# A change to a kernel

A Trainium2 kernel in Tile. Each change is traced through the code before it is run; then its result is given, and at the end why.

## The inputs

From the reference program:

~~~python
D_MODEL = 2048
BATCH = 1
SEQ = 256
DEPTH = 1
CHUNK = 64
Q_BLOCK = 128
PLE_DIM = 256
EPS = 1e-6
DN_HEADS = 8
DN_HEAD_DIM = 128
DN_WIDTH = DN_HEADS * DN_HEAD_DIM
CONV_K = 4
MLA_HEADS = 8
MLA_NOPE = 128
MLA_ROPE = 64
MLA_V = 128
KV_RANK = 512
MLA_WIDTH = MLA_HEADS * MLA_V
ROPE_BASE = 10000.0
D_FF = 4 * D_MODEL
IN_SIZES = (DN_WIDTH, DN_WIDTH, DN_WIDTH, DN_WIDTH, DN_HEADS, DN_HEADS,
            MLA_HEADS * (MLA_NOPE + MLA_ROPE), KV_RANK, MLA_ROPE, D_MODEL, D_MODEL)
D_IN = sum(IN_SIZES)
D_MIX = D_MODEL
D_SSD = D_MIX // 2
SSD_HEAD_DIM = 64
SSD_HEADS = D_SSD // SSD_HEAD_DIM
SSD_GROUPS = 2
SSD_HEADS_PER_GROUP = SSD_HEADS // SSD_GROUPS
SSD_STATE = 128
SSD_CONV = 5
SSD_CHUNK = 128
SSD_CONV_DIM = D_SSD + 2 * SSD_GROUPS * SSD_STATE
D_POOL = D_MIX - D_SSD
POOL_WINDOWS = (2, 4, 8, 16)
POOL_GROUPS = len(POOL_WINDOWS)
POOL_GROUP_DIM = D_POOL // POOL_GROUPS
D_IN_PROJ = D_SSD + SSD_CONV_DIM + 2 * SSD_HEADS + D_POOL
D_FF_2 = 5632
FFN_CONV = 3
def setup_inputs(seed=0):
    out = dict(first_inputs(seed))
    for name, value in second_inputs(seed + 1).items():
        if name != "x":
            out[name + "_2"] = value
    return out
def setup_inputs(seed=0):
    import zlib
    import numpy as np
    out = dict(_drawn_inputs(seed))
    spreads = {}
    factors = {'mix_norm': 4.323,
     'dn_out_norm': 7.83,
     'ckv_norm': 8.0,
     'q_nope_norm': 8.0,
     'q_rope_norm': 8.0,
     'k_nope_norm': 8.0,
     'k_rope_norm': 8.0,
     'mlp_norm': 11.19,
     'ple_norm': 200.0,
     'mix_norm_pre_2': 107.637,
     'mix_norm_post_2': 200.0,
     'ssd_conv_b_2': 200.0,
     'ssd_d_2': 200.0,
     'ssd_norm_2': 200.0,
     'ffn_norm_pre_2': 131.656,
     'ffn_norm_post_2': 200.0,
     'ffn_conv_b_2': 188.56,
     'ple_norm_pre_2': 200.0,
     'ple_norm_post_2': 200.0,
     'pool_scale_2': 4.958,
     'p': 8.0,
     'w_ple_gate': 8.0,
     'w_ple': 8.0,
     'ssd_a_log_2': 3.489}
    for name, (base, spread) in spreads.items():
        noise = np.random.default_rng([zlib.crc32(name.encode()), seed]).standard_normal(out[name].shape)
        drawn = base * np.exp(spread * noise) if base else spread * noise
        out[name] = __import__('jax').numpy.asarray(drawn.astype(out[name].dtype))
    for name, factor in factors.items():
        out[name] = (out[name] * factor).astype(out[name].dtype)
    return out
~~~

## The kernel

This version passes the check below. Parts that the changes do not touch are left out, as marked.

~~~python
import numpy as _np
import concourse.bass as bass
import concourse.tile as tile
from concourse import mybir
F32 = mybir.dt.float32
F32R = mybir.dt.float32r
I32 = mybir.dt.int32
AF = mybir.ActivationFunctionType
ALU = mybir.AluOpType
AX = mybir.AxisListType
PSUM = bass.MemoryType.PSUM
P = 128
T = 256
D = 2048
EPS = 1e-6
# ... lines 16 to 22 stand in the diff
MQ_COLS = [MQ0 + 192 * h + c for h in range(8) for c in range(128)] + [
    MQ0 + 192 * h + 128 + c for h in range(8) for c in range(64)]
KV_COLS = [256 * h + c for h in range(8) for c in range(128)] + [
    256 * h + 128 + c for h in range(8) for c in range(128)]
QKV_ORDER = [t * 8 + 2 * p + h2 for p in range(4) for h2 in range(2) for t in range(3)]
XBC_ORDER = [8, 9, 10, 11, 0, 1, 2, 3, 4, 5, 6, 7]
U_ORDER = [6, 7, 4, 5, 2, 3, 0, 1]
DTZ_COLS = list(range(2560, 2592)) + list(range(0, 1024))
NQ = 4
QK = 11
def pieces_as(nk, ncol, per_chunk, per_piece):
    out, k = [], 0
    while k < nk:
        c = min(per_chunk, nk - k)
        ps, j = [], 0
        while j < c:
            n = min(per_piece, c - j)
            ps.append(n)
            j += n
        out.append(ps)
        k += c
    return out
class Weights:
    def __init__(self):
        self.plan = []
        self.size = {}
        self.jobs = []
    def _chunk(self, name, src, ncols, pieces, width):
        off = self.size.get(name, 0)
        self.plan.append((name, off, ncols, [n * width for n in pieces], pieces))
        self.size[name] = off + P * ncols
        self.jobs.append((name, src))
    def as_group(self, name, cols, k0, nk, per_chunk=4, per_piece=2):
        ncol = len(cols)
        k = k0
        for ps in pieces_as(nk, ncol, per_chunk, per_piece):
            n = sum(ps)
            self._chunk(name, ("as", k, n, cols), n * ncol, ps, ncol)
            k += n
# ... lines 62 to 66 left out
    def ws_tile(self, name, c0, k0, nk):
        for k in range(k0, k0 + nk, 16):
            n = min(16, k0 + nk - k)
            ps = [min(8, n - j) for j in range(0, n, 8)]
            self._chunk(name, ("as", k, n, range(c0, c0 + P)), n * P, ps, P)
def make_plan():
# ... lines 73 to 80 left out
        w.ws_tile("w_in", f * P, 0, 16)
    for n in range(4):
        w.as_group("w_in", range(GA0 + n * 512, GA0 + n * 512 + 512), 0, 16)
    for n in range(3):
        w.as_group("w_in", MQ_COLS[n * 512:(n + 1) * 512], 0, 16)
    for n in range(4):
        w.as_group("w_branch_a", range(n * 512, n * 512 + 512), 0, 8)
    for n in range(4):
        w.as_group("w_in", range(GB0 + n * 512, GB0 + n * 512 + 512), 0, 16)
        w.as_group("w_branch_b", range(n * 512, n * 512 + 512), 0, 8)
    for n in range(4):
        w.as_group("w_out", range(n * 512, n * 512 + 512), 0, 16)
    for q in range(4):
        for f in range(16):
            w.ws_tile("w_mlp_up", (q * 16 + f) * P, 0, 16)
        for n in range(4):
            w.as_group("w_mlp_down", range(n * 512, n * 512 + 512), q * 16, 16)
    for n in range(4):
        w.as_group("w_ple", range(n * 512, n * 512 + 512), 0, 2)
        w.as_group("w_ple_gate", range(n * 512, n * 512 + 512), 0, 16)
    for i in XBC_ORDER[:4]:
        w.ws_tile("w_in_2", 1024 + i * P, 0, 16)
    for n in range(3):
        w.as_group("w_in_2", DTZ_COLS[n * 352:(n + 1) * 352], 0, 16, 4, 2)
    for i in XBC_ORDER[4:]:
        w.ws_tile("w_in_2", 1024 + i * P, 0, 16)
    for i in U_ORDER:
# ... lines 108 to 117 stand in the diff
        for f in range(QK):
            w.ws_tile("w_ffn_up_2", (q * QK + f) * P, 0, 16)
            w.ws_tile("w_ffn_up_2", 5632 + (q * QK + f) * P, 0, 16)
        for n in range(4):
            w.as_group("w_ffn_down_2", range(n * 512, n * 512 + 512), q * QK, QK)
    for n in range(2, 4):
        w.as_group("w_ple_2", range(n * 512, n * 512 + 512), 0, 2)
    for n in range(4):
        w.as_group("w_ple_gate_2", range(n * 512, n * 512 + 512), 0, 16)
    w.again(4)
    return w
SMALL = [("g_mix", 16), ("g_mlp", 16), ("g_ple", 16), ("g_mix2", 16), ("g_ffn2", 16), ("g_ple2", 16),
         ("ckvn", 4), ("dnn", 1), ("qnn", 1), ("knn", 1), ("ssdn", 8), ("pscale", 8), ("convw", 96),
         ("dtb", 8), ("alog", 8), ("qrn", 64), ("krn", 64), ("sconvw", 60), ("sconvb", 12),
         ("fconvw", 132), ("fconvb", 44), ("sdtb", 32), ("salog", 32), ("sd", 16), ("inv", 32)]
SM_OFF, _o = {}, 0
for _n, _w in SMALL:
    SM_OFF[_n] = (_o, _w)
    _o += _w
SM_W = _o
CR = ["ui", "slow", "sup", "ones"]
CM = ["ident", "ones", "ui", "li", "sup", "slow", "nm1", "m2", "m4", "m8", "m16", "m32", "m64"]
def const_masks():
    i = _np.arange(P)[:, None]
    j = _np.arange(P)[None, :]
    def lev(s):
        return (i // (2 * s) == j // (2 * s)) & ((i // s) % 2 == 1) & ((j // s) % 2 == 0)
# ... lines 145 to 156 left out
class Act:
    def __init__(self, hi, lo):
        self.hi, self.lo = hi, lo
        self.jobs = {}
    def h(self, k):
        return self.hi[k // 2][:, (k % 2) * T:(k % 2) * T + T]
    def l(self, k):
        return self.lo[k // 2][:, (k % 2) * T:(k % 2) * T + T]
class Job:
    def __init__(self, gen, after):
        self.gen, self.after, self.done = gen, after, False
    def step(self):
        try:
            next(self.gen)
        except StopIteration:
            self.done = True
class Kernel:
    def __init__(self, nc, tc, A, out, plan, pools):
        self.nc, self.tc, self.A, self.out, self.plan = nc, tc, A, out, plan
        self.cpool, self.rpool, self.hlpool, self.spool, self.smpool, self.tpool, self.accp, self.msp = pools
        self.side = []
        self.width = 3
        self.dma_pos = self.split_pos = self.pos = 0
        self.raws, self.splits = {}, {}
        self.piece_list = []
        for ci, (_, _, _, widths, nks) in enumerate(plan):
            c = 0
# ... lines 184 to 191 stand in the diff
        return self.msp.tile([P, 512], F32, tag="ms", name=name)
    def acc(self, name="acc"):
        return self.accp.tile([P, 512], F32, tag="acc", name=name)
    def small(self, w, name):
        return self.smpool.tile([P, w], F32, tag=f"s{16 if w <= 16 else 64}", name=name)
    def keep(self, w, name):
        return self.cpool.tile([P, w], F32, tag=name, name=name)
    def sm(self, name, a=0, b=None):
        o, w = SM_OFF[name]
        return self.smalls[:, o + a:o + (w if b is None else b)]
    def cm(self, name):
        i = CM.index(name)
        return self.masks[:, i * P:(i + 1) * P]
    def cr(self, name):
        i = CR.index(name)
        return self.masks_r[:, i * P:(i + 1) * P]
    def mm_exact(self, o, mask, hi, lo, start=True, stop=True):
        self.nc.tensor.matmul(o, lhsT=self.cr(mask), rhs=hi, start=start, stop=False)
        self.nc.tensor.matmul(o, lhsT=self.cr(mask), rhs=lo, start=False, stop=stop)
    def split_small(self, src, w, name):
        hi = self.cpool.tile([P, w], F32R, tag=name + "h", name=name + "h")
        lo = self.cpool.tile([P, w], F32R, tag=name + "l", name=name + "l")
        self.nc.vector.tensor_copy(hi, src)
        self.nc.vector.tensor_tensor(out=lo, in0=src, in1=hi.bitcast(F32), op=ALU.subtract)
        return hi, lo
    def masked(self, name, mask, parts, cs, eng=None):
# ... lines 218 to 256 left out
    def take(self):
        self.ahead()
        r = self.splits.pop(self.pos)
        self.pos += 1
        return r
    def job(self, gen, after=()):
        j = Job(gen, [x for x in after if x is not None])
        self.side.append(j)
        return j
    def pump(self, width=None):
        n = 0
        for j in list(self.side):
            if n == (width or self.width):
                break
            if all(x.done for x in j.after):
                j.step()
                n += 1
                if j.done:
                    self.side.remove(j)
    def finish(self, *jobs):
        for j in jobs:
            if j is None or j.done:
                continue
            self.finish(*j.after)
            while not j.done:
                j.step()
            self.side.remove(j)
# ... lines 284 to 290 stand in the diff
        while k < nk:
            if at and at[0] == k:
# ... lines 293 to 304 stand in the diff
                    nc.tensor.matmul(o, lhsT=al, rhs=rh, start=False, stop=k == nk - 1)
                k += 1
            self.pump()
        for m in ms:
            evac(m, ps[m][:, :ncol])
    def mm3_ws(self, o, wh, wl, act, k, start, stop):
        mm = self.nc.tensor.matmul
        mm(o, lhsT=wh, rhs=act.h(k), start=start, stop=False)
        mm(o, lhsT=wh, rhs=act.l(k), start=False, stop=False)
        mm(o, lhsT=wl, rhs=act.h(k), start=False, stop=stop)
    def ws_tile(self, act, nk, evac):
        ps = self.acc()
        o = ps[:, :T]
        k = 0
        while k < nk:
            hi, lo, n = self.take()
            for kk in range(n):
                self.finish(act.jobs.get(k // 2))
                self.mm3_ws(o, hi[:, kk * P:(kk + 1) * P], lo[:, kk * P:(kk + 1) * P], act, k, k == 0, k == nk - 1)
                k += 1
            self.pump()
        evac(o)
    def tt(self, eng, out, a, b, op=ALU.mult):
        eng.tensor_tensor(out=out, in0=a, in1=b, op=op)
    def rsqrt(self, dst, ssq, scale, eps, w):
        V = self.nc.vector
        v = self.small(w, "rs_v")[:, :w]
# ... lines 332 to 365 left out
    def split_to(self, hi, lo, src, scale=None):
        nc = self.nc
        if scale is None:
# ... lines 369 to 374 left out
    def new_act(self, nk, name):
        n = (nk + 1) // 2
        return Act([self.slot(f"{name}h{i}", F32R) for i in range(n)],
                   [self.slot(f"{name}l{i}", F32R) for i in range(n)])
    def act_pair(self, act, kp, src, scale=None):
# ... lines 380 to 384 left out
        if scale is None:
# ... lines 386 to 390 left out
    def act_cols(self, act, res, n, g=None, wait=0):
        def one(kp, j):
            for _ in range(wait):
                yield
            self.act_pair(act, kp, lambda m, kk: res[m][n][:, (2 * j + kk) * P:(2 * j + kk + 1) * P],
                          None if g is None else lambda kk: self.sm(g, 2 * kp + kk, 2 * kp + kk + 1))
            yield
        for j in range(2):
            act.jobs[2 * n + j] = self.job(one(2 * n + j, j))
# ... lines 400 to 454 left out
    def gates(self, ba):
        nc, V = self.nc, self.nc.vector
        V4 = lambda t: t.rearrange("p (q m h) -> p q m h", q=4, m=2)
        self.beta = self.keep(16, "beta")
        self.gg = self.keep(16, "gg")
        self.egc = self.keep(16, "egc")
        self.ed = self.keep(16, "ed")
        self.be = self.keep(16, "be")
        for m in range(2):
            nc.scalar.activation(out=V4(self.beta)[:, :, m, :], in_=self.v3(ba[m][:, 64:72], 4), func=AF.Sigmoid)
            V.tensor_tensor(out=V4(self.gg)[:, :, m, :], in0=self.v3(ba[m][:, 72:80], 4),
                            in1=self.v3(self.sm("dtb"), 4), op=ALU.add)
        yield
        self.softplus(self.gg, 16)
        yield
        ea = self.small(8, "ea")[:, :8]
        nc.scalar.activation(out=ea, in_=self.sm("alog"), func=AF.Exp)
        for m in range(2):
            gv = V4(self.gg)[:, :, m, :]
            V.scalar_tensor_tensor(out=gv, in0=gv, scalar=-1.0, in1=self.v3(ea, 4), op0=ALU.mult, op1=ALU.mult)
        yield
        self.ggs = self.split_small(self.gg, 16, "gs")
        yield
        ps = self.ms("gc")
        nc.tensor.matmul(ps[:, 0:16], lhsT=self.cm("ui"), rhs=self.gg, start=True, stop=True)
        nc.tensor.matmul(ps[:, 16:32], lhsT=self.cm("slow"), rhs=self.gg, start=True, stop=True)
# ... lines 481 to 488 stand in the diff
        def evac(ps):
            w = self.sm("convw", f * 4, f * 4 + 4)
            y = self.tpool.tile([P, T], F32, tag="cv", name="cv")
            nc.scalar.activation(out=y, in_=ps, func=AF.Copy, scale=w[:, 3:4])
            for j in (1, 2, 3):
                nc.vector.scalar_tensor_tensor(out=y[:, j:], in0=ps[:, :T - j], scalar=w[:, 3 - j:4 - j],
                                               in1=y[:, j:], op0=ALU.mult, op1=ALU.add)
            nc.scalar.activation(out=dst[:, col:col + T], in_=y, func=AF.Silu)
        return evac
    def delta(self, p, qT, kT, vT, zs, oact):
        nc, V, G = self.nc, self.nc.vector, self.nc.gpsimd
        cm, bc, rep, v3 = self.cm, self.bc, self.rep, self.v3
        ident = cm("ident")
        u4 = lambda t, u: t[:, u * P:(u + 1) * P]
        fm = lambda t, u: t[:, (u % 2) * T + (u // 2) * P:(u % 2) * T + (u // 2 + 1) * P]
        cs = slice(p * 4, p * 4 + 4)
        beta, gg, egc, ed, be = (t[:, cs] for t in (self.beta, self.gg, self.egc, self.ed, self.be))
        def per(fn):
            for u in range(4):
                fn(u)
        r1 = self.masked("rhs1", "slow", self.ggs, cs)
        r2 = self.masked("rhs2", "ui", self.ggs, cs)
        yield
        yield
        sg = self.ms("sg")
        self.mm_exact(sg, "ui", *r1)
# ... lines 515 to 528 left out
        G.tensor_tensor(out=v3(mb, 4), in0=rep(cm("slow"), 4), in1=bc(beta, P), op=ALU.mult)
# ... lines 530 to 550 left out
        V.tensor_tensor(out=v3(vb, 4), in0=v3(pv, 4), in1=bc(beta, P), op=ALU.mult)
# ... lines 552 to 638 left out
        yield
    def cossin(self):
        nc, V = self.nc, self.nc.vector
        pos = self.cpool.tile([P, 2], I32, tag="pos", name="pos")
        nc.gpsimd.dma_start(out=pos, in_=self.A["pos"])
        pf = self.keep(2, "posf")
        with self.tc.issue_after(self.after_start.ins):
            V.tensor_copy(pf, pos)
        a = self.small(64, "ang")
        k = self.small(64, "angk")
        self.sin = self.keep(64, "sin")
        self.cos = self.keep(64, "cos")
        for m in range(2):
            V.tensor_scalar(out=a[:, m * 32:m * 32 + 32], in0=self.sm("inv"), scalar1=pf[:, m:m + 1], scalar2=None, op0=ALU.mult)
        yield
        V.tensor_scalar(out=k, in0=a, scalar1=float(1 / (2 * _np.pi)), scalar2=None, op0=ALU.mult)
        V.tensor_scalar(out=k, in0=k, scalar1=12582912.0, scalar2=None, op0=ALU.add)
        V.tensor_scalar(out=k, in0=k, scalar1=12582912.0, scalar2=None, op0=ALU.subtract)
        rest = _np.pi * 2
        for sh in (5, 12, 19, 26, None):
            c = rest if sh is None else float(_np.round(rest * 2.0 ** sh) / 2.0 ** sh)
            V.scalar_tensor_tensor(out=a, in0=k, scalar=-c, in1=a, op0=ALU.mult, op1=ALU.add)
            rest -= c
        lim = float(_np.nextafter(_np.float32(_np.pi), _np.float32(0)))
        V.tensor_scalar(out=a, in0=a, scalar1=lim, scalar2=-lim, op0=ALU.min, op1=ALU.max)
        yield
        nc.scalar.activation(out=self.sin, in_=a, func=AF.Sin)
# ... lines 666 to 673 stand in the diff
        s = src.rearrange("p (h c d) -> p h c d", h=nh, c=2)
        o = out.rearrange("p (h c d) -> p h c d", h=nh, c=2)
        cos = self.cos[:, m * 32:m * 32 + 32].unsqueeze(1).to_broadcast([P, nh, 32])
        sin = self.sin[:, m * 32:m * 32 + 32].unsqueeze(1).to_broadcast([P, nh, 32])
        t = self.tpool.tile([P, T], F32, tag="rope", name="ropet", bufs=2)[:, :nh * 32].rearrange("p (h d) -> p h d", h=nh)
        G.tensor_tensor(out=o[:, :, 0, :], in0=s[:, :, 0, :], in1=cos, op=ALU.mult)
        G.tensor_tensor(out=t, in0=s[:, :, 1, :], in1=sin, op=ALU.mult)
        G.tensor_tensor(out=o[:, :, 0, :], in0=o[:, :, 0, :], in1=t, op=ALU.subtract)
        t = self.tpool.tile([P, T], F32, tag="rope", name="ropet", bufs=2)[:, :nh * 32].rearrange("p (h d) -> p h d", h=nh)
        G.tensor_tensor(out=o[:, :, 1, :], in0=s[:, :, 1, :], in1=cos, op=ALU.mult)
        G.tensor_tensor(out=t, in0=s[:, :, 0, :], in1=sin, op=ALU.mult)
        G.tensor_tensor(out=o[:, :, 1, :], in0=o[:, :, 1, :], in1=t, op=ALU.add)
    def ckv(self, ba, bx, act):
        nc, V = self.nc, self.nc.vector
        st = self.small(4, "ckst")
        for m in range(2):
            self.square_sum(ba[m][:, 0:512], st[:, m:m + 1], 512)
            self.square_sum(bx[m][:, 0:64], st[:, 2 + m:3 + m], 64)
        self.rckv = self.keep(2, "rckv")
        rk = self.small(2, "rkr")
        self.rsqrt(self.rckv, st[:, 0:2], 1.0 / 512, EPS, 2)
        self.rsqrt(rk[:, 0:2], st[:, 2:4], 1.0 / 64, EPS, 2)
        yield
        for kp in range(2):
            self.act_pair(act, kp, lambda m, kk: ba[m][:, (2 * kp + kk) * P:(2 * kp + kk + 1) * P],
                          lambda kk: self.sm("ckvn", 2 * kp + kk, 2 * kp + kk + 1))
            yield
# ... lines 701 to 766 left out
    def attention(self, p, qn, kn, qr, vt, oact):
# ... lines 768 to 771 left out
        for m in range(2):
            nk = P * (m + 1)
            ps = self.ms("sc")
            for h in range(2):
                o = ps[:, h * nk:(h + 1) * nk]
                nc.tensor.matmul(o, lhsT=qn[:, h * T + m * P:h * T + (m + 1) * P], rhs=kn[:, h * T:h * T + nk], start=True, stop=False)
                nc.tensor.matmul(o, lhsT=qr[:, m * P:(m + 1) * P], rhs=self.krT[:, h * T:h * T + nk], start=False, stop=True)
            s3 = self.v3(ps[:, :2 * nk], 2)
            V.memset(s3[0:64, :, nk - 64:nk], NEG)
# ... lines 781 to 783 left out
            for h in range(2):
                nc.scalar.activation(out=Pm[m][:, h * nk:(h + 1) * nk], in_=ps[:, h * nk:(h + 1) * nk], func=AF.Exp,
                                     scale=scale, bias=mx[:, 2 + h:3 + h], accum_out=mx[:, 4 + h:5 + h])
            V.reciprocal(mx[:, 6:8], mx[:, 4:6])
            p3 = self.v3(Pm[m][:, :2 * nk], 2)
            G.tensor_tensor(out=p3, in0=p3, in1=self.bc(mx[:, 6:8], nk), op=ALU.mult)
# ... lines 790 to 810 left out
    def block1(self):
# ... lines 812 to 815 left out
        for n in range(2):
            def evac(m, ps, n=n):
# ... lines 818 to 822 left out
            self.as_group(xa, 16, 296, evac)
        for i, n in enumerate(CR):
            nc.gpsimd.tensor_copy(self.masks_r[:, i * P:(i + 1) * P], self.cm(n))
        jg = self.job(self.gates(bx))
        jc = self.job(self.cossin())
        ca = self.new_act(4, "ca")
        jkv = self.job(self.ckv(ba, bx, ca), [jc])
# ... lines 830 to 833 left out
        self.finish(jkv)
        for n in range(2):
# ... lines 836 to 840 left out
            jk.append(self.job(self.nope_T(src, outs, "knn", 2)))
# ... lines 842 to 847 left out
        for p in range(4):
# ... lines 849 to 852 left out
            jd.append(self.job(self.delta(p, *t3, zs, oa), [jg] + jd[-2:-1]))
            oa.jobs[p] = jd[-1]
# ... lines 855 to 858 left out
        for n in range(2):
# ... lines 860 to 863 left out
            jq.append(self.job(self.nope_T(src, outs, "qnn", 2)))
        src = [self.slot(f"qrs{m}") for m in range(2)]
        self.as_group(xa, 16, 512, lambda m, ps, src=src: S.activation(out=src[m], in_=ps, func=AF.Copy))
        qrT = [self.slot(f"qrT{j}") for j in range(2)]
        jr = self.job(self.rope_q(src, qrT), [jc])
        ob = self.new_act(8, "ob")
        for p in range(4):
            ob.jobs[p] = self.job(self.attention(p, qnT[p], knT[p], qrT[p // 2][:, (p % 2) * T:(p % 2) * T + T],
                                                 [vt[0][p // 2], vt[1][p // 2]], ob), [jq[p // 2], jk[p // 2], jr])
        for n in range(4):
            def evac(m, ps, n=n):
                V.tensor_tensor(out=ga[m][n], in0=ga[m][n], in1=ps, op=ALU.mult)
            self.as_group(oa, 8, 512, evac)
        ya = self.new_act(16, "ya")
        for n in range(4):
            gb = [self.slot(f"gb{m}") for m in range(2)]
            self.as_group(xa, 16, 512, lambda m, ps, gb=gb: S.activation(out=gb[m], in_=ps, func=AF.Sigmoid))
            def evac(m, ps, n=n, gb=gb):
                V.tensor_tensor(out=gb[m], in0=gb[m], in1=ps, op=ALU.mult)
                G.tensor_tensor(out=ga[m][n], in0=ga[m][n], in1=gb[m], op=ALU.add)
            self.as_group(ob, 8, 512, evac)
            self.act_cols(ya, ga, n, wait=1)
        self.xr = [[self.slot(f"xr{m}{n}") for n in range(4)] for m in range(2)]
        for n in range(4):
            for m in range(2):
                G.dma_start(out=self.xr[m][n], in_=self.A["x"][m * P:(m + 1) * P, n * 512:(n + 1) * 512])
        xr = self.xr
        parts = self.keep(8, "st1")
        ha = self.new_act(16, "ha")
        for n in range(4):
            def evac(m, ps, n=n):
                V.tensor_tensor(out=xr[m][n], in0=xr[m][n], in1=ps, op=ALU.add)
# ... lines 896 to 902 stand in the diff
        self.mlp(ha, r2)
        self.ple1()
    def mlp(self, ha, r2):
        nc, V, S = self.nc, self.nc.vector, self.nc.scalar
        xr = self.xr
        for q in range(4):
            hid = self.new_act(16, "hid")
            for f in range(16):
                def evac(ps, f=f):
                    t = self.tpool.tile([P, T], F32, tag="cv", name="relu")
                    S.activation(out=t, in_=ps, func=AF.Relu)
                    V.tensor_tensor(out=t, in0=t, in1=t, op=ALU.mult)
                    self.split_to(hid.h(f), hid.l(f), t)
                self.ws_tile(ha, 16, evac)
            if q == 3:
                self.pact = self.load_p("p")
                self.pa = self.new_act(16, "pla")
                self.parts = self.keep(8, "st2")
            for n in range(4):
                def evac(m, ps, n=n):
                    V.scalar_tensor_tensor(out=xr[m][n], in0=ps, scalar=r2[:, m:m + 1], in1=xr[m][n],
                                           op0=ALU.mult, op1=ALU.add)
                self.as_group(hid, 16, 512, evac)
# ... lines 926 to 932 stand in the diff
            self.nc.gpsimd.dma_start(out=pt[:, m * T:(m + 1) * T], in_=self.A[name][m * P:(m + 1) * P, :])
        a = self.new_act(2, name)
        def one():
            yield
            yield
            self.act_pair(a, 0, lambda m, kk: pt[:, m * T + kk * P:m * T + (kk + 1) * P])
            yield
        a.jobs[0] = self.job(one())
        return a
    def ple1(self):
        V, G, S = self.nc.vector, self.nc.gpsimd, self.nc.scalar
        xr = self.xr
        pact = self.pact
        r = self.rstd_from(self.parts, "rstd2")
        parts = self.keep(8, "st3")
        self.ia = self.new_act(16, "ia")
        for n in range(4):
            pw = [self.slot(f"pw{m}") for m in range(2)]
            self.as_group(pact, 2, 512, lambda m, ps: S.activation(out=pw[m], in_=ps, func=AF.Copy))
            def evac(m, ps):
                t = self.slot("sg")
                S.activation(out=t, in_=ps, func=AF.Sigmoid, scale=r[:, m:m + 1])
                V.tensor_tensor(out=t, in0=t, in1=pw[m], op=ALU.mult)
                V.tensor_tensor(out=xr[m][n], in0=xr[m][n], in1=t, op=ALU.add)
# ... lines 957 to 963 stand in the diff
        h = taps // 2
        self.nc.scalar.activation(out=y, in_=x, func=AF.Identity, scale=w[:, h:h + 1], bias=b)
        for j in range(taps):
            d = j - h
            if d < 0:
                V.scalar_tensor_tensor(out=y[:, -d:], in0=x[:, :T + d], scalar=w[:, j:j + 1], in1=y[:, -d:],
                                       op0=ALU.mult, op1=ALU.add)
            elif d > 0:
                V.scalar_tensor_tensor(out=y[:, :T - d], in0=x[:, d:], scalar=w[:, j:j + 1], in1=y[:, :T - d],
                                       op0=ALU.mult, op1=ALU.add)
    def xbc_evac(self, i, dst):
        def evac(ps):
            self.finish(self.jrb)
            x = self.tpool.tile([P, T], F32, tag="cx", name="cx", bufs=2)
            y = self.tpool.tile([P, T], F32, tag="cv", name="cv")
            self.nc.vector.tensor_tensor(out=x, in0=ps, in1=self.rb_in2, op=ALU.mult)
            self.dconv(y, x, self.sm("sconvw", i * 5, i * 5 + 5), self.sm("sconvb", i, i + 1), 5)
            self.nc.scalar.activation(out=dst, in_=y, func=AF.Silu)
        return evac
    def ssd_prep(self, BC):
        nc, G = self.nc, self.nc.gpsimd
        yield
        ps = self.ms("cb")
        for g in range(2):
            for m in range(2):
                s = slice(g * T + m * P, g * T + (m + 1) * P)
# ... lines 990 to 998 left out
        for u in range(4):
            nc.tensor.transpose(ps[:, u * P:(u + 1) * P], BC[0][:, u * P:(u + 1) * P], self.cm("ident"))
        self.bt = self.slot("bt")
        nc.scalar.activation(out=self.bt, in_=ps, func=AF.Copy)
        yield
    def ssd_dt(self, dtr):
        nc, V = self.nc, self.nc.vector
        for m in range(2):
            s = dtr[:, m * 32:(m + 1) * 32]
            V.tensor_tensor(out=s, in0=s, in1=self.sm("sdtb"), op=ALU.add)
        self.softplus(dtr, 64)
        yield
        yield
        ea = self.small(32, "sea")[:, :32]
        nc.scalar.activation(out=ea, in_=self.sm("salog"), func=AF.Exp)
        self.da = self.keep(64, "da")
        for m in range(2):
            s = slice(m * 32, (m + 1) * 32)
            V.scalar_tensor_tensor(out=self.da[:, s], in0=dtr[:, s], scalar=-1.0, in1=ea, op0=ALU.mult, op1=ALU.mult)
        self.das = self.split_small(self.da, 64, "das")
        yield
        yield
        ps = self.ms("acs")
        for i, (mask, m, d) in enumerate((("slow", 0, 0), ("sup", 1, 1), ("li", 0, 1), ("ui", 1, 0))):
            nc.tensor.matmul(ps[:, i * 16:(i + 1) * 16], lhsT=self.cm(mask),
                             rhs=self.da[:, m * 32 + d * 16:m * 32 + d * 16 + 16], start=True, stop=True)
        self.eac = self.keep(64, "eac")
# ... lines 1026 to 1032 stand in the diff
        bc, rep, v3, cm = self.bc, self.rep, self.v3, self.cm
        f = slice(m * 32 + q * 4, m * 32 + q * 4 + 4)
        b = slice(m * 32 + 16 + q * 4, m * 32 + 16 + q * 4 + 4)
        g = q // 2
        cs = slice(g * T + m * P, g * T + (m + 1) * P)
        rf = self.masked("rf", "ui", self.das, f)
        rb = self.masked("rb", "li", self.das, b, V)
        yield
        yield
        ps = self.ms("seg")
        self.mm_exact(ps, "slow", *rf, stop=False)
        self.mm_exact(ps, "sup", *rb, start=False)
        nc.scalar.activation(out=W, in_=ps, func=AF.Exp)
        yield
        t1 = self.slot("wf")
        t2 = self.slot("wb")
        G.tensor_tensor(out=v3(t1, 4), in0=rep(self.cbu[:, cs], 4), in1=bc(dtr[:, f], P), op=ALU.mult)
        V.tensor_tensor(out=v3(t2, 4), in0=rep(self.cbl[:, cs], 4), in1=bc(dtr[:, b], P), op=ALU.mult)
        G.tensor_tensor(out=t1, in0=t1, in1=t2, op=ALU.add)
        V.tensor_tensor(out=W, in0=W, in1=t1, op=ALU.mult)
        yield
    def ssd_y(self, q, xsT, W, BC, zs, ys):
        nc, V, G = self.nc, self.nc.vector, self.nc.gpsimd
        bc, v3, cm = self.bc, self.v3, self.cm
        g = q // 2
        yield
        ps = self.ms("xst")
# ... lines 1060 to 1090 left out
        for m in range(2):
# ... lines 1092 to 1100 left out
            G.tensor_tensor(out=ys[m][g][:, (q % 2) * T:(q % 2) * T + T], in0=yo[:, s],
                            in1=zs[m][g][:, (q % 2) * T:(q % 2) * T + T], op=ALU.mult)
            yield
    def ssd_out(self, g, ys, act):
        V = self.nc.vector
        yield
        st = self.small(2, "sost")
        r = self.small(2, "sor")
        for m in range(2):
            self.square_sum(ys[m][g], st[:, m:m + 1], 512)
        self.rsqrt(r[:, :2], st[:, :2], 1.0 / 512, EPS, 2)
        yield
        for m in range(2):
            V.tensor_scalar(out=ys[m][g], in0=ys[m][g], scalar1=r[:, m:m + 1], scalar2=None, op0=ALU.mult)
        yield
        for j in range(2):
            self.act_pair(act, 2 * g + j, lambda m, kk: ys[m][g][:, (2 * j + kk) * P:(2 * j + kk + 1) * P],
                          lambda kk: self.sm("ssdn", 4 * g + 2 * j + kk, 4 * g + 2 * j + kk + 1))
            yield
    def pool_evac(self, i, dst):
        nc, V = self.nc, self.nc.vector
        gi = i // 2
        def evac(ps):
# ... lines 1124 to 1138 left out
        return evac
# ... lines 1140 to 1144 left out
    def block2(self):
        nc, V, G, S = self.nc, self.nc.vector, self.nc.gpsimd, self.nc.scalar
        xr, ia, r = self.xr, self.ia, self.r_in2
        self.rb_in2 = self.keep(T, "rb2")
        self.jrb = self.job(self.rstd_rows(self.rb_in2, r, "rb2"))
# ... lines 1150 to 1152 left out
        jp = self.job(self.ssd_prep(BC))
        self.width = W1
        zs = [[self.slot(f"zz{m}{n}") for n in range(2)] for m in range(2)]
        dtr = self.keep(64, "dtr")
        W = [[self.slot(f"W{m}{q}") for q in range(4)] for m in range(2)]
        for n in range(3):
            def evac(m, ps, n=n):
                if n == 0:
                    V.tensor_scalar(out=dtr[:, m * 32:(m + 1) * 32], in0=ps[:, 0:32], scalar1=r[:, m:m + 1], scalar2=None, op0=ALU.mult)
                a = max(n * 352 - 32, 0)
                b = n * 352 + 320
                while a < b:
                    e = min(b, (a // 512 + 1) * 512)
                    c = a - (n * 352 - 32)
                    S.activation(out=zs[m][a // 512][:, a % 512:a % 512 + e - a], in_=ps[:, c:c + e - a], func=AF.Silu,
                                 scale=r[:, m:m + 1])
                    a = e
            self.as_group(ia, 16, 352, evac)
            if n == 0:
                jt = self.job(self.ssd_dt(dtr))
                jw = [self.job(self.ssd_w(m, q, dtr, W[m][q]), [jt, jp]) for q in range(4) for m in range(2)]
        ys = [[self.slot(f"ys{m}{g}") for g in range(2)] for m in range(2)]
        ma = self.new_act(16, "ma")
        jy = []
        self.width = W2
        for q in range(4):
            xsT = self.slot("xsT")
            for f in range(2):
# ... lines 1181 to 1187 stand in the diff
        for j in range(2):
            G.dma_start(out=self.rcnt[j], in_=self.A["rcnt"][:, j * 512:(j + 1) * 512])
        for i in U_ORDER:
            self.ws_tile(ia, 16, self.pool_evac(i, (mx.h(i), mx.l(i))))
        def pool_mix(gp2):
            hi, lo, _ = self.take()
            for j, (g, f) in enumerate((g, f) for g in gp2 for f in range(2)):
                ps = self.acc()[:, :T]
                for k in range(2):
                    c = (2 * j + k) * P
                    self.mm3_ws(ps, hi[:, c:c + P], lo[:, c:c + P], mx, 2 * g + k, k == 0, k == 1)
                k = 8 + 2 * g + f
                self.split_to(ma.h(k), ma.l(k), ps, self.sm("pscale", k - 8, k - 7))
            self.pump()
        pool_mix((3, 2))
        self.width = 3
        gp = self.row_bc("mix_norm_post_2")
        mix = [[self.slot(f"mix{m}{n}") for n in range(4)] for m in range(2)]
        parts = self.keep(8, "st4")
        pact = self.load_p("p_2")
        for n in range(4):
# ... lines 1209 to 1215 stand in the diff
                self.pw[m][n] = self.slot(f"pw{m}{n}")
                S.activation(out=self.pw[m][n], in_=ps, func=AF.Copy)
            self.as_group(pact, 2, 512, evac)
        rp = self.rstd_from(parts, "rstd4")
        fa = self.new_act(16, "fa")
        parts = self.keep(8, "st5")
        for n in range(2):
            ple_w(n)
        self.post_add(mix, rp, fa, parts, "g_ffn2")
        rf = self.rstd_from(parts, "rstd5")
        self.ffn(fa, rf, lambda: [ple_w(n) for n in (2, 3)])
        self.ple2()
    def post_add(self, src, rp, act, parts, g):
        V = self.nc.vector
        xr = self.xr
        for n in range(4):
            for m in range(2):
                if m and n:
                    self.nc.scalar.activation(out=src[m][n], in_=src[m][n], func=AF.Copy, scale=rp[:, m:m + 1])
                    self.nc.gpsimd.tensor_tensor(out=xr[m][n], in0=xr[m][n], in1=src[m][n], op=ALU.add)
                else:
# ... lines 1237 to 1243 stand in the diff
        nc, V, G, S = self.nc, self.nc.vector, self.nc.gpsimd, self.nc.scalar
        rb = self.keep(T, "rb5")
        jrb = self.job(self.rstd_rows(rb, rf, "rb5"))
        ff = [[self.slot(f"ff{m}{n}") for n in range(4)] for m in range(2)]
        parts = self.keep(8, "st6")
        gp = None
        for q in range(NQ):
            hid = self.new_act(QK, "fh")
            for f in range(QK):
                i = q * QK + f
                gt = self.tpool.tile([P, T], F32, tag="gt", name="gt", bufs=2)
                def evac_g(ps, i=i, gt=gt):
                    self.finish(jrb)
                    x = self.tpool.tile([P, T], F32, tag="cx", name="cx", bufs=2)
                    y = self.tpool.tile([P, T], F32, tag="cv", name="cv")
                    V.tensor_tensor(out=x, in0=ps, in1=rb, op=ALU.mult)
                    self.dconv(y, x, self.sm("fconvw", i * 3, i * 3 + 3), self.sm("fconvb", i, i + 1), 3)
                    S.activation(out=gt, in_=y, func=AF.Gelu_apprx_tanh)
                def evac_v(ps, f=f, gt=gt):
                    V.tensor_tensor(out=gt, in0=gt, in1=ps, op=ALU.mult)
                    self.split_to(hid.h(f), hid.l(f), gt)
                self.ws_tile(fa, 16, evac_g)
                self.ws_tile(fa, 16, evac_v)
            if q == NQ - 1:
                gp = self.row_bc("ffn_norm_post_2")
            for n in range(4):
                def evac(m, ps, n=n):
# ... lines 1271 to 1277 left out
                self.as_group(hid, QK, 512, evac)
# ... lines 1279 to 1289 left out
    def ple2(self):
        V, G, S = self.nc.vector, self.nc.gpsimd, self.nc.scalar
        xr = self.xr
# ... lines 1293 to 1296 left out
        for n in range(4):
            def evac(m, ps, n=n):
# ... lines 1299 to 1303 left out
            if n < 3:
                self.as_group(self.la, 16, 512, evac)
                continue
            for m in range(2):
                self.as_group(self.la, 16, 512, evac, ms=(m,))
# ... lines 1309 to 1311 left out
                for j in range(4):
                    if j == 2:
                        S.activation(out=t[m][j], in_=t[m][j], func=AF.Copy, scale=s[:, 1:2])
                        G.tensor_tensor(out=t[m][j], in0=t[m][j], in1=xr[m][j], op=ALU.add)
                    else:
                        V.scalar_tensor_tensor(out=t[m][j], in0=t[m][j], scalar=s[:, 1:2], in1=xr[m][j],
# ... lines 1318 to 1328 left out
def layout(inputs):
# ... lines 1330 to 1333 left out
    for name, job in w.jobs:
        m = src[name]
        if job[0] == "tiles":
            blk = _np.concatenate([m[k * P:(k + 1) * P, c:c + P] for c, k in job[1]], axis=1)
            parts.setdefault(name, []).append(blk.reshape(-1))
            continue
        _, k, n, cols = job
# ... lines 1341 to 1384 left out
~~~

## The check

Each version is built for the chip and then run in the instruction-level simulator with its race detector on. The run must end, and the outputs must be finite and agree with the reference within bounds. A version can fail by a data race, a semaphore race, a deadlock, NaN or inf, wrong values, a read of memory that it has not written, or a refusal by the build. The simulator fills memory that was never written with NaN and refuses most reads of bytes that still belong to an earlier tile. Tile gives a tile its slot at its first write; tiles of one tag take their slots in the order in which the code first writes them, while other ready work may be reordered; a deadlock over slots is found when the kernel is built.

## Change 1, to the kernel above

~~~diff
--- before.py
+++ after.py
@@ -16,7 +16,7 @@
 NEG = -1.0e30
 RAW_BUFS = 4
 HL_BUFS = 3
-W1, W2, W3 = 1, 2, 3
+W1, W2, W3 = 1, 2, 2
 N_SLOT = 58
 Q0, K0, V0, Z0, B0, MQ0, CKV0, GA0, GB0 = 0, 1024, 2048, 3072, 4096, 4112, 5648, 6224, 8272
 S1_COLS = list(range(CKV0, CKV0 + 576)) + list(range(B0, B0 + 16))
@@ -108,10 +108,11 @@
         w.ws_tile("w_in_2", 2592 + i * P, 0, 16)
     w.tiles("pool_w_2", [(f * P, 2 * g + k) for g in (3, 2) for f in range(2) for k in range(2)])
     for n in range(4):
-        w.as_group("w_out_2", range(n * 512, n * 512 + 512), 0, 8)
+        for k in (0, 12, 4):
+            w.as_group("w_out_2", range(n * 512, n * 512 + 512), k, 4)
         if n == 0:
             w.tiles("pool_w_2", [(f * P, 2 * g + k) for g in (1, 0) for f in range(2) for k in range(2)])
-        w.as_group("w_out_2", range(n * 512, n * 512 + 512), 8, 8)
+        w.as_group("w_out_2", range(n * 512, n * 512 + 512), 8, 4)
     for n in range(2):
         w.as_group("w_ple_2", range(n * 512, n * 512 + 512), 0, 2)
     for q in range(NQ):
@@ -184,8 +185,6 @@
             for w, n in zip(widths, nks):
                 self.piece_list.append((ci, c, c + w, n))
                 c += w
-    def tap(self, name, ap):
-        pass
     def slot(self, name, dtype=F32):
         return self.spool.tile([P, 512], dtype, tag="slot", name=name)
     def ms(self, name="ms"):
@@ -284,7 +283,7 @@
     def drain(self):
         while self.side:
             self.pump()
-    def as_group(self, act, nk, ncol, evac, ms=(0, 1), at=None):
+    def as_group(self, act, nk, ncol, evac, ms=(0, 1), at=None, order=None):
         nc = self.nc
         ps = {m: self.acc() for m in ms}
         k = 0
@@ -293,12 +292,13 @@
                 at[1]()
             hi, lo, n = self.take()
             for kk in range(n):
-                self.finish(act.jobs.get(k // 2))
+                ka = k if order is None else order[k]
+                self.finish(act.jobs.get(ka // 2))
                 rh = hi[:, kk * ncol:(kk + 1) * ncol]
                 rl = lo[:, kk * ncol:(kk + 1) * ncol]
                 for m in ms:
-                    ah = act.h(k)[:, m * P:(m + 1) * P]
-                    al = act.l(k)[:, m * P:(m + 1) * P]
+                    ah = act.h(ka)[:, m * P:(m + 1) * P]
+                    al = act.l(ka)[:, m * P:(m + 1) * P]
                     o = ps[m][:, :ncol]
                     nc.tensor.matmul(o, lhsT=ah, rhs=rh, start=k == 0, stop=False)
                     nc.tensor.matmul(o, lhsT=ah, rhs=rl, start=False, stop=False)
@@ -481,8 +481,6 @@
         nc.scalar.activation(out=self.egc, in_=ps[:, 0:16], func=AF.Exp)
         nc.scalar.activation(out=self.ed, in_=ps[:, 16:32], func=AF.Exp)
         V.tensor_tensor(out=self.be, in0=self.beta, in1=self.egc, op=ALU.mult)
-        self.tap("beta", self.beta)
-        self.tap("gg", self.gg)
         yield
     def conv_qkv(self, f, dst, col):
         nc = self.nc
@@ -666,8 +664,6 @@
         V.scalar_tensor_tensor(out=k, in0=a, scalar=-1.0, in1=a, op0=ALU.mult, op1=ALU.min)
         V.tensor_scalar(out=k, in0=k, scalar1=float(_np.pi / 2), scalar2=None, op0=ALU.add)
         nc.scalar.activation(out=self.cos, in_=k, func=AF.Sin)
-        self.tap("sin", self.sin)
-        self.tap("cos", self.cos)
         yield
     def rope(self, out, src, nh, m):
         G = self.nc.gpsimd
@@ -896,7 +892,6 @@
             self.as_group(ya, 16, 512, evac)
             self.act_cols(ha, xr, n, "g_mlp")
             self.stat_cols(parts, xr, n)
-            self.tap(f"xmix{n}", xr[0][n])
         r = self.rstd_from(parts, "rstd1")
         r2 = self.keep(2, "rstd1sq")
         V.tensor_tensor(out=r2, in0=r, in1=r, op=ALU.mult)
@@ -926,7 +921,6 @@
                 if q == 3:
                     self.act_cols(self.pa, xr, n, "g_ple")
                     self.stat_cols(self.parts, xr, n)
-                    self.tap(f"xmlp{n}", xr[0][n])
     def load_p(self, name):
         pt = self.slot(name)
         for m in range(2):
@@ -957,7 +951,6 @@
             self.as_group(self.pa, 16, 512, evac)
             self.act_cols(self.ia, xr, n, "g_mix2")
             self.stat_cols(parts, xr, n)
-            self.tap(f"xple{n}", xr[0][n])
         self.r_in2 = self.rstd_from(parts, "rstd3")
     def dconv(self, y, x, w, b, taps):
         V = self.nc.vector
@@ -1026,7 +1019,6 @@
         nc.scalar.activation(out=self.eac, in_=ps[:, :64], func=AF.Exp)
         V.tensor_tensor(out=self.eac[:, 0:16], in0=self.eac[:, 0:16], in1=dtr[:, 0:16], op=ALU.mult)
         V.tensor_tensor(out=self.eac[:, 16:32], in0=self.eac[:, 16:32], in1=dtr[:, 48:64], op=ALU.mult)
-        self.tap("sdt", dtr)
         yield
     def ssd_w(self, m, q, dtr, W):
         nc, V, G = self.nc, self.nc.vector, self.nc.gpsimd
@@ -1181,7 +1173,7 @@
                 self.ws_tile(ia, 16, self.xbc_evac(2 * q + f, xsT[:, f * T:(f + 1) * T]))
             jy.append(self.job(self.ssd_y(q, xsT, [W[0][q], W[1][q]], BC, zs, ys), jw[2 * q:2 * q + 2]))
             if q % 2:
-                ma.jobs[2 * q - 2] = ma.jobs[2 * q - 1] = self.job(self.ssd_out(q // 2, ys, ma), jy[-2:])
+                ma.jobs[q - 1] = ma.jobs[q] = self.job(self.ssd_out(q // 2, ys, ma), jy[-2:])
         self.width = W3
         mx = self.new_act(8, "mx")
         self.rcnt = [self.slot(f"rcnt{j}") for j in range(2)]
@@ -1209,7 +1201,8 @@
             def evac(m, ps, n=n):
                 self.square_sum(ps, parts[:, m * 4 + n:m * 4 + n + 1], 512)
                 V.tensor_tensor(out=mix[m][n], in0=ps, in1=gp[n], op=ALU.mult)
-            self.as_group(ma, 16, 512, evac, at=(8, lambda: pool_mix((1, 0))) if n == 0 else None)
+            self.as_group(ma, 16, 512, evac, at=(12, lambda: pool_mix((1, 0))) if n == 0 else None,
+                          order=[0, 1, 2, 3, 12, 13, 14, 15, 4, 5, 6, 7, 8, 9, 10, 11])
         self.pw = [[None] * 4 for _ in range(2)]
         def ple_w(n):
             def evac(m, ps):
@@ -1237,7 +1230,6 @@
                     V.scalar_tensor_tensor(out=xr[m][n], in0=src[m][n], scalar=rp[:, m:m + 1], in1=xr[m][n],
                                            op0=ALU.mult, op1=ALU.add)
             self.act_cols(act, xr, n, g)
-            self.tap(f"x{g}{n}", xr[0][n])
         for n in range(4):
             self.stat_cols(parts, xr, n)
     def ffn(self, fa, rf, filler):
~~~

### Trace

1. The hunks in diff order.
 - `W3` goes from 3 to 2: fewer side jobs stepped per pump in the `U_ORDER` phase.
 - `make_plan`: `w_out_2` per n becomes four groups of 4 k-tiles, starting at 0, 12, 4, 8. The `pool_w_2` tiles for n == 0 stand before the last group.
 - `tap` is deleted, and its calls with it (gates, cossin, block1, mlp, ple1, ssd_dt, post_add).
 - `as_group` gains `order`; activation index `ka` replaces `k` in `finish`, `act.h` and `act.l`.
 - `ma.jobs` keys change from `2 * q - 2`, `2 * q - 1` to `q - 1`, `q`.
 - The `ma` group uses `at=(12, ...)` and a 16-entry `order`.

2. Does the weight stream still match its consumer? `as_group` in the plan with nk=4 calls `pieces_as(4, 512, 4, 2)`, giving one chunk `[2, 2]`. The old nk=8 call gave two such chunks, so each n still has four chunks and eight pieces of width 1024. The stream for n=0 is k 0..3, 12..15, 4..7, the pool tiles, then 8..11. The consumer's `order` has 0..3 at positions 0..3, 12..15 at 4..7, 4..7 at 8..11 and 8..11 at 12..15. First trip: position 0, weight row 0, activation 0. Middle: position 5, weight row 13, `order[5]` = 13. Last: position 15, weight row 11, `order[15]` = 11. Each product pairs the same contraction index.

3. Where does the pool chunk fall? The loop variable `k` counts positions and advances by 2 per piece: 0, 2, ..., 10, 12. `at[0] == k` holds exactly once, at 12, before `take`. By then six pieces have been taken, which is three chunks. The plan puts the pool tiles after three groups, so `pool_mix((1, 0))` takes its own chunk. For n = 1..3 neither side has a pool chunk. The body of `w.tiles` is left out, but its call and its single `take` are unchanged.

4. Is DRAM packed in the new order? `_chunk` advances `size[name]` and appends to `jobs` in one call, so offsets follow plan order. `layout` walks `w.jobs` and unpacks `_, k, n, cols = job`, so each block carries its own k. The packing lines after that are left out; what shows is a per-job k, and k0 values other than 0 are already used for `w_mlp_down`. The total is 16 tiles per n as before. `w.again(4)` follows the unchanged `w_ple_gate_2` groups at the end of the plan.

5. Does accumulation open and close properly? `start=k == 0` and `stop=k == nk - 1` stay on the position. Position 0 opens with k == 0, and position 15 closes. Had they used `ka`, `stop` would have come at position 7; they do not. The Trainium skill's PSUM page requires the first matmul of a group to clear the written bits and the rest not to, and this holds for each of the two `acc` tiles. `pool_mix` in the middle opens its own `acc` tiles, as it did at position 8; two live tiles do not share a bank, so its starts do not clear the open groups.

6. Who writes each part of `ma` before its read? `ssd_out(g)` calls `act_pair(act, 2 * g + j)`, so g=0 writes pairs 0 and 1, and g=1 writes pairs 2 and 3. `pool_mix` writes `8 + 2 * g + f`: (3, 2) gives 14, 15, 12, 13 and (1, 0) gives 10, 11, 8, 9.
 - Positions 0..3 read pairs 0, 1. Keys at q=1 are 0 and 1, so `finish` completes `ssd_out(0)` and its `after` list first.
 - Positions 4..7 read 12..15, pairs 6, 7, with no job. `pool_mix((3, 2))` ran in straight-line code before this group.
 - Positions 8..11 read 4..7, pairs 2, 3. Keys at q=3 are now 2 and 3, so `finish` completes `ssd_out(1)`.
 - Positions 12..15 read 8..11, written by the `at` call just before.
 All four quarters are covered.

7. Did the old keys carry a protection now lost? At q=3 they were 4 and 5, guarding k 8..11, which that job does not write; pairs 2, 3 relied on pumping alone. Under the new keys the reduced `W3` can leave `ssd_out(1)` unfinished after the U phase, and the key forces it. The reduced width is therefore not able to expose an unwritten read of `ma`.

8. Can the slower pumping deadlock the slot pool? The U phase has 8 tiles of two pieces, so 16 pumps: 32 steps instead of up to 48. If the side jobs lag, live at its start are about xr 8, ia 16, BC and bt 3, zs 4, W 8, xsT 4, which is 43, with rcnt adding 2 to give 45 of `N_SLOT` 58. `mx` adds two slots per two U tiles, against 8 job steps; each completed `ssd_y` releases two W and one xsT. Temporaries and `ys` add a few. Some bodies are left out, so the sum is an estimate, but it leaves headroom. After U the 16 ia slots lose their last reader, before `gp`, `mix` and `p_2` need space. Remaining jobs are emitted by `finish` before the group's evacuation writes `mix`, so those readers stand earlier in code than that demand.

9. Can forced completion inside the open group hang? `finish` first finishes `j.after`, runs the generator to its end, and removes it once; the second key sees `done`. It is reached from `as_group`, not from within `pump`, so no generator is re-entered. Its PE work uses `ms` tiles while the two `acc` tiles stay open, the same mix that `self.pump()` creates between pieces. PE starts and completes matmuls in program order by the Trainium skill's TensorE page, and Tile adds the cross-engine waits.

10. Do the removed taps take anything away? `tap` was `pass`; no instruction or wait went with it. In `gates`, `cossin` and `ssd_dt` the `yield` stays, so step counts are equal. No printed line still calls it; whether a left-out line does cannot be checked.

11. Other callers of `as_group` leave `order` at None, so `ka = k`. The list has 16 entries for nk 16. No new operand or engine appears; only the summation order changes, by fp32 rounding.

12. Weighing: no fault appears in the printed lines. The riskiest new access is positions 8..11 reading `ma` pairs 2 and 3 after less pumping; `ma.jobs[q - 1] = ma.jobs[q]` with `self.finish(act.jobs.get(ka // 2))` closes it. The residual risk is slot pressure in unseen bodies. The forecast is that the version should pass.

Verdict before the run: it passes the check (chance of passing: 88 in 100).

### Result

The version passed the check.

## Why change 1 passed

A near version read memory that it had not written, or went out of bounds:

~~~text
RuntimeError: Attempt to read data for sbuf tensor mah2_15523 (id: 2247) accessed memory that's potentially conflicting with
  - xsT_16044 (line 189, 
~~~

From that version to this one:

~~~diff
--- before.py
+++ after.py
@@ -1174,5 +1174,5 @@
             jy.append(self.job(self.ssd_y(q, xsT, [W[0][q], W[1][q]], BC, zs, ys), jw[2 * q:2 * q + 2]))
             if q % 2:
-                ma.jobs[2 * q - 2] = ma.jobs[2 * q - 1] = self.job(self.ssd_out(q // 2, ys, ma), jy[-2:])
+                ma.jobs[q - 1] = ma.jobs[q] = self.job(self.ssd_out(q // 2, ys, ma), jy[-2:])
         self.width = W3
         mx = self.new_act(8, "mx")
~~~

The riskiest place is positions 8..11 of the first `w_out_2` group. The new `order` puts activations 4..7 there, which are pairs 2 and 3 of `ma`. `ssd_out(1)` writes them through `act_pair(act, 2 * g + j`, in a side job that pumping alone need not have finished.

`ma.jobs[q - 1] = ma.jobs[q]` gives keys 2 and 3 at q = 3, so `self.finish(act.jobs.get(ka // 2))` runs that job and its `after` list before those matmuls are written.

The near version differs only in this line. Its keys at q = 3 were 4 and 5, so `get(2)` and `get(3)` returned None. The matmul on `mah2`, the high half of pair 2, was then written before the job's write. Its message says the read of `mah2` conflicts with `xsT`, an earlier tile's bytes in the slot.

The kernel before the change had the same wrong keys and read pairs 2 and 3 at positions 4..7. Nothing but pumping protected it: `W3` was 3, and the jobs evidently finished in time. Which of the narrower width and other edits exposed the gap is not run separately.

The deciding rule comes from code and message: a matmul written ahead of the side job's write cannot be ordered after it. The pass settles nothing about the chip.

The trace in hindsight. The forecast was right. Steps 6 and 7 decided it: keys 2 and 3 now guard pairs 2 and 3, while the old keys 4 and 5 guarded `k 8..11, which that job does not write`. The near run confirms step 7's claim that the job can still be unfinished at that read. Step 8's slot sum rested on left-out lines and was marked an estimate; step 4 rested on the unseen packing in `layout`, and step 10 on unseen callers of `tap`. The pass settles all three doubts for the checker: no slot deadlock, weights in matching order, no missing `tap`.

To carry over. When a change reorders reads of tiles that side jobs fill, or slows the pumping, check that each job is registered under the very indices it writes. A wrong key can stay hidden while pumping happens to finish first.
